# A change to a kernel

A Trainium2 kernel in raw Bass. Each change is traced through the code before it is run; then its result is given, and at the end why.

## The inputs

From the reference program:

~~~python
D_MODEL = 1024
BATCH = 1
SEQ = 512
DEPTH = 1
GRID_W = 64
CTX_LEN = 256
HEAD_DIM = 64
ATT_W = D_MODEL // 2
NA_HEADS = ATT_W // HEAD_DIM
NA_ROWS_MAX = 8
NA_COLS = 16
NA_QCOLS = 16
SG_W = D_MODEL // 4
SG_GROUPS = 4
SG_CHUNK = 128
CV_W = D_MODEL // 4
CV_GROUPS = 4
CV_KERNEL = 31
MIX_W = ATT_W + SG_W + CV_W
N_IN = 3 * ATT_W + 2 * SG_W + 2 * CV_W
D_FF = 256 * ((8 * D_MODEL // 3 + 255) // 256)
FFN_KERNEL = 3
EPS = 1e-6
NEG_INF = -1e30
ATT_HEADS = 8
ATT_WIDTH = ATT_HEADS * HEAD_DIM
CONV_GROUPS = 8
CONV_WIDTH = D_MODEL - ATT_WIDTH
CONV_K = 3
FFN_CONV_K = 3
D_FF_2 = 2816
Q_BLOCK = 128
RMS_EPS = 1e-6
IN_COLS = 3 * ATT_WIDTH + 3 * CONV_WIDTH + 2 * D_MODEL
IN_SPLITS = (ATT_WIDTH, 2 * ATT_WIDTH, 3 * ATT_WIDTH,
             3 * ATT_WIDTH + CONV_WIDTH, 3 * ATT_WIDTH + 2 * CONV_WIDTH,
             3 * ATT_WIDTH + 3 * CONV_WIDTH, 3 * ATT_WIDTH + 3 * CONV_WIDTH + D_MODEL)
_drawn_inputs = setup_inputs
def setup_inputs(seed=0):
    out = dict(first_inputs(seed))
    for name, value in second_inputs(seed + 1).items():
        if name != "x":
            out[name + "_2"] = value
    return out
def setup_inputs(seed=0):
    import zlib
    import numpy as np
    out = dict(_drawn_inputs(seed))
    spreads = {}
    factors = {'norm1_g': 2.992,
     'na_rpb': 4.91,
     'sg_norm_g': 6.116,
     'sg_norm_b': 8.0,
     'sg_b': 3.152,
     'cv_b': 8.0,
     'cv_norm_g': 18.297,
     'cv_norm_b': 40.027,
     'ffn_conv_b': 21.477,
     'norm2_g': 6.006}
    for name, (base, spread) in spreads.items():
        noise = np.random.default_rng([zlib.crc32(name.encode()), seed]).standard_normal(out[name].shape)
        drawn = base * np.exp(spread * noise) if base else spread * noise
        out[name] = __import__('jax').numpy.asarray(drawn.astype(out[name].dtype))
    for name, factor in factors.items():
        out[name] = (out[name] * factor).astype(out[name].dtype)
    return out
~~~

## The kernel

This version passes the check below. Parts that the changes do not touch are left out, as marked.

~~~python
from contextlib import ExitStack
import numpy as np
import concourse.bass as bass
from concourse import mybir
from concourse.alu_op_type import AluOpType as ALU
F32 = mybir.dt.float32
F32R = mybir.dt.float32r
ACT = mybir.ActivationFunctionType
AX = mybir.AxisListType
P = 128
D = 1024
KC = D // P
T = 512
TT = T // P
CTX = 256
CT = CTX // P
HD = 64
HEADS = 8
ATT = HEADS * HD
AC = ATT // P
SG = 256
SC = SG // P
CV = 256
CC = CV // P
TAPS = 31
PAD = TAPS // 2
DFF = 2816
FC = DFF // P
GRID_W = 64
ROWS = T // GRID_W
WIN = 16
SPAN = 32
GROUP = 8
CBLK = GRID_W // WIN
RPB_W = 31
WINDOW = WIN + (ROWS - 1) * RPB_W + SPAN
SPAN_START = [min(max(WIN * b - WIN // 2, 0), GRID_W - SPAN) for b in range(CBLK)]
SPAN_OFFS = sorted({SPAN_START[b] - WIN * b for b in range(CBLK)}, reverse=True)
SCALE = HD ** -0.5
EPS = 1e-6
NEG = -1e30
SLOT = 1024
COLUMN_SIZES = [
# ... lines 44 to 49 left out
COLUMNS = {}
# ... lines 51 to 54 left out
N_COLUMNS = _at
CONST_SIZES = [
# ... lines 57 to 59 left out
CONSTS = {}
# ... lines 61 to 64 left out
N_CONSTS = _at
class Queue:
    def __init__(self, engine, sem):
        self.engine, self.sem, self.count, self.waited = engine, sem, 0, {}
    def wait(self, *after):
        need = {}
        for sem, count in flat(after):
            if count > self.waited.get(sem.num, 0):
                self.waited[sem.num] = count
                need[sem.num] = (sem, count)
        for sem, count in need.values():
            self.engine.wait_ge(sem, count)
    def do(self, step, *after):
        self.wait(*after)
        self.count += 1
        step(self.engine).then_inc(self.sem, 1)
        return (self.sem, self.count)
    def load(self, counter, dst, src, *after):
        self.wait(*after)
        counter[1] += 16
        self.engine.dma_start(dst, src).then_inc(counter[0], 16)
        return (counter[0], counter[1])
def flat(marks):
    out = []
    for m in marks:
        if m is None:
            continue
        out += flat(m) if isinstance(m, list) else [m]
    return out
class Banks:
    def __init__(self, tensors, turning):
        self.tensors, self.free, self.turning, self.at = tensors, [None] * len(tensors), turning, -1
    def take(self):
        self.at = (self.at + 1) % self.turning
        return self.at
class WeightStream:
    RAW, SPLIT = 3, 3
    def __init__(self, order, pauses, raw, hi, lo, counters, sync, act, dve):
        self.pauses = list(pauses)
        self.order, self.raw, self.hi, self.lo, self.counters = order, raw, hi, lo, counters
        self.sync, self.act, self.dve, self.takers = sync, act, dve, {}
        self.raw_free, self.split_free = [None] * self.RAW, [None] * self.SPLIT
        self.arrived, self.ready = {}, {}
        self.loaded = self.prepared = self.n_split = self.next = self.used = 0
        for _ in range(self.RAW):
            self.load_next()
    def load_next(self):
        i = self.loaded
        if i < len(self.order):
            _, src, n, _ = self.order[i]
            slot = i % self.RAW
            dst = self.raw[:, slot, 0:n]
            if len(src.shape) == 3:
                dst = dst.rearrange("p (k n) -> p k n", k=src.shape[1])
            self.arrived[i] = self.sync.load(self.counters[slot], dst, src, self.raw_free[slot])
            self.loaded += 1
    def prepare_next(self):
# ... lines 122 to 137 left out
        self.load_next()
    def prepare_ahead(self):
        while (self.prepared < len(self.order) and self.n_split < self.used + self.SPLIT
               and self.prepared not in self.pauses[:1]):
            self.prepare_next()
    def resume(self):
        if self.prepared in self.pauses[:1]:
            self.pauses.pop(0)
            self.prepare_ahead()
    def next_tile(self, ahead=True):
        if ahead:
            self.prepare_ahead()
        while self.order[self.next][0] != "split":
            self.next += 1
        self.next += 1
        self.used += 1
        return self.ready[self.next - 1]
def two_blocks(nc, io, out):
    with ExitStack() as whole:
        def sb(stack, name, shape, dt=F32):
            return stack.enter_context(nc.sbuf_tensor(name, shape, dt))
        def counter(name):
            return [whole.enter_context(nc.semaphore(name)), 0]
        pe, act, dve, pool, sync = (
            Queue(engine, counter(f"s_{name}")[0])
            for name, engine in (("pe", nc.tensor), ("act", nc.scalar), ("dve", nc.vector), ("pool", nc.gpsimd),
                                 ("sync", nc.sync)))
        def everyone():
            return [(q.sem, q.count) for q in (pe, act, dve, pool)]
        x = sb(whole, "x_res", [P, KC, T])
        h_hi = sb(whole, "h_hi", [P, KC, T], F32R)
        h_lo = sb(whole, "h_lo", [P, KC, T], F32R)
        cols = sb(whole, "cols_sb", [P, N_COLUMNS])
        consts = sb(whole, "consts_sb", [P, N_CONSTS])
# ... lines 172 to 174 left out
        squares = sb(whole, "squares", [P, 2, T])
# ... lines 176 to 183 left out
        bank = [whole.enter_context(nc.psum_tensor(f"bank{b}", [P, T], F32)) for b in range(8)]
        banks = Banks(bank, 6)
        free = banks.free
        NORM_BANKS = (6, 7)
        def col(name, i=0):
            at = COLUMNS[name][0] + i
            return cols[:, at:at + 1]
        def cols_of(name):
            at, n = COLUMNS[name]
            return cols[:, at:at + n]
        def const(name):
            at, n = CONSTS[name]
            return consts[:, at:at + n]
        identity = const("identity")
        SIDE_BY_SIDE = 2
        def blocks_of(name):
            w = io[name]
            n_out, _, kc, _ = w.shape
            sizes = [kc] if kc <= KC else [8, 7, 7]
            return [[("split", w[o, :, sum(sizes[:i]):sum(sizes[:i + 1]), :], n * P, (sum(sizes[:i]), n))
                     for i, n in enumerate(sizes)] for o in range(n_out)]
        def wide_of(name):
            w = io[name]
            return [[("split", w[t, :, :, :], w.shape[2] * w.shape[3], (t * w.shape[2], w.shape[2]))]
                    for t in range(w.shape[0])]
        def in_turn(plans, extra=(), each=0):
            extra, order = list(extra), []
            for tile in (t for tiles in plans for t in tiles):
                order.append(tile)
                order += extra[:each]
                del extra[:each]
            return order + extra
# ... lines 216 to 223 left out
        for half in (range(AC, KC), range(AC)):
            order += [("split", io["w_out"][o, :, half[0]:half[-1] + 1, :], AC * P, (half[0], AC)) for o in range(KC)]
        pauses = [len(order) + 1]
        up = blocks_of("w_ffn_up")
        order += in_turn([up[i] for f in range(FC) for i in (f, FC + f)])
        order += in_turn(blocks_of("w_ffn_down"))
        pauses.append(len(order) + 1)
        order += in_turn(blocks_of("w_qk2") + wide_of("w_v2"))
        order += in_turn(blocks_of("w_conv3"))
        gates, atts, convs = blocks_of("w_gates2"), blocks_of("w_att2"), blocks_of("w_convb2")
        order += in_turn([p for o in range(KC) for p in (gates[o], gates[KC + o], atts[o], convs[o])])
        order += in_turn(blocks_of("w_out2"))
        pauses.append(len(order) + 1)
        up = blocks_of("w_up2")
        order += in_turn([up[i] for f in range(FC) for i in (f, FC + f)])
        order += in_turn(blocks_of("w_down2"))
        silu_c = sb(whole, "silu_c", [P, KC, 2])
        c_in = sync.load(counter("s_c"), silu_c[:, :, :], io["c_cols"])
        x_in = [act.load(counter(f"s_x{i}"), x[:, 2 * i:2 * i + 2, :], io["x"][:, 2 * i:2 * i + 2, :])
                for i in range(KC // 2)]
        cols_in = act.load(counter("s_cols"), cols[:, :], io["cols"])
        consts_in = act.load(counter("s_consts"), consts[:, :], io["consts"])
        stream = WeightStream(order, pauses, raw, w_hi, w_lo, [counter(f"s_raw{i}") for i in range(WeightStream.RAW)],
                              sync, act, dve)
        ones_set = dve.do(lambda e: e.memset(ones[:, :], 1.0))
        def product(e, dst, lhs_hi, lhs_lo, rhs_hi, rhs_lo, first, last):
            e.matmul(dst, lhs_hi, rhs_lo, start=first, stop=False)
            e.matmul(dst, lhs_lo, rhs_hi, start=False, stop=False)
            return e.matmul(dst, lhs_hi, rhs_hi, start=False, stop=last)
        def linear_steps(b, n_tiles, chunks, src_hi, src_lo, src_marks):
            first, last = min(chunks), max(chunks)
            for _ in range(n_tiles):
                s, w_marks, (k0, n) = stream.next_tile()
                for j in range(n):
                    k, w = k0 + j, slice(j * P, (j + 1) * P)
                    mark = pe.do(lambda e: product(e, bank[b][:, :], w_hi[:, s, w], w_lo[:, s, w], src_hi[:, k, :],
                                                   src_lo[:, k, :], k == first, k == last),
                                 w_marks, src_marks[k], free[b] if k == first else None)
                    if j == n - 1:
                        stream.split_free[s] = [mark]
                    yield
            return b, mark
        def finished(steps):
            while True:
                try:
                    next(steps)
                except StopIteration as end:
                    return end.value
        def linear(n_tiles, k_total, src_hi, src_lo, src_marks):
            return finished(linear_steps(banks.take(), n_tiles, range(k_total), src_hi, src_lo, src_marks))
        def linear_side_by_side(k_total, src_hi, src_lo, src_marks):
# ... lines 275 to 277 left out
            for k in range(k_total):
                w = slice(k * P, (k + 1) * P)
                for i, (s, w_marks, _) in enumerate(tiles):
                    b = out_banks[i]
                    marks[i] = pe.do(lambda e: product(e, bank[b][:, :], w_hi[:, s, w], w_lo[:, s, w], src_hi[:, k, :],
                                                       src_lo[:, k, :], k == 0, k == k_total - 1),
                                     w_marks, src_marks[k], free[b] if k == 0 else None)
            for i, (s, _, _) in enumerate(tiles):
                stream.split_free[s] = [marks[i]]
            return list(zip(out_banks, marks))
        def linears(n, k_total, src_hi, src_lo, src_marks):
            yield from linear_side_by_side(k_total, src_hi, src_lo, src_marks)
            for _ in range(n - SIDE_BY_SIDE):
                yield linear(1, k_total, src_hi, src_lo, src_marks)
        def split(value, mark, dst_hi, dst_lo, dst_free=None):
            hi = act.do(lambda e: e.activation(dst_hi, value, ACT.Copy), mark, dst_free)
            lo = dve.do(lambda e: e.tensor_tensor(dst_lo, value, dst_hi.bitcast(F32), ALU.subtract), mark, hi, dst_free)
            return [hi, lo]
        square_free, buffer_free = [None, None], [None, None]
        turn = {"norm": 0, "square": 0, "buffer": 0}
        class Norm:
            def __init__(self, n_tok, total=None):
                self.n_tok, self.total, self.total_mark = n_tok, total, everyone()
                self.waiting, self.seen, self.summed = None, 0, 0
                self.b = NORM_BANKS[turn["norm"] % 2]
                self.at = (turn["norm"] % 2) * TT
                turn["norm"] += 1
            def square(self, v, mark, scale=1.0):
                self.add_waiting()
                first, self.seen = self.seen == 0, self.seen + 1
                if self.total is not None and first:
                    self.total_mark = act.do(lambda e: e.activation(self.total, v, ACT.Square, scale=scale), mark,
                                             self.total_mark)
                    return
                i = turn["square"] % len(square_free)
                turn["square"] += 1
                m = act.do(lambda e: e.activation(squares[:, i, 0:self.n_tok], v, ACT.Square, scale=scale), mark,
                           square_free[i])
                self.waiting = (i, m)
            def add_waiting(self):
                if self.waiting is not None:
                    (i, m), self.waiting = self.waiting, None
                    part = squares[:, i, 0:self.n_tok]
                    if self.total is None:
                        self.sum_over_partitions(part, m, KC)
                        square_free[i] = [self.mark]
                    else:
                        self.total_mark = dve.do(lambda e: e.tensor_tensor(self.total, self.total, part, ALU.add), m,
                                                 self.total_mark)
                        square_free[i] = [self.total_mark]
            def sum_over_partitions(self, part, mark, parts):
                k, nt = self.summed, self.n_tok // P
                self.summed += 1
                def sums(e):
                    for t in range(nt):
                        mm = e.matmul(bank[self.b][:, t:t + 1], part[:, t * P:(t + 1) * P], ones[:, :],
                                      start=(k == 0 and t == 0), stop=(k == parts - 1 and t == nt - 1),
                                      skip_group_check=True)
                    return mm
                self.mark = pe.do(sums, mark, ones_set, free[self.b] if k == 0 else None)
            def end_of_sums(self):
                if self.total is not None and not self.summed:
                    self.sum_over_partitions(self.total, self.total_mark, 2)
                    (i, m), self.waiting = self.waiting, None
                    self.sum_over_partitions(squares[:, i, 0:self.n_tok], m, 2)
                    square_free[i] = [self.mark]
                self.add_waiting()
                stream.resume()
            def factors(self):
                self.end_of_sums()
                nt, b, at = self.n_tok // P, self.b, self.at
                s, f = std[:, at:at + nt], rstd[:, at:at + nt]
                root = act.do(lambda e: e.activation(s, bank[b][:, 0:nt], ACT.Sqrt, scale=1.0 / D, bias=col("eps")),
                              self.mark, cols_in)
                return f, [dve.do(lambda e: e.reciprocal(f, s), root), root]
            def finish(self):
                f, marks = self.factors()
                return self.b, spread(f, marks, self.b)
        def spread(f, marks, b):
            def mm(e):
                for t in range(f.shape[1]):
                    m = e.matmul(bank[b][:, t * P:(t + 1) * P], f[:, t:t + 1].to_broadcast([P, P]), identity,
                                 start=True, stop=True)
                return m
            return pe.do(mm, marks, consts_in)
        def apply_norm(factor_bank, factor_mark, chunk, chunk_marks, n_tok, a_of, b_of, params, dst_hi, dst_lo, dst_free):
            marks, factor = [], bank[factor_bank][:, 0:n_tok]
            lows, last = [], None
            for k in range(KC):
                i = turn["buffer"] % 2
                turn["buffer"] += 1
                src, v, n, a = chunk(k), exact[:, i, 0:n_tok], normed[:, i, 0:n_tok], a_of(k)
                if b_of is None:
                    last = dve.do(lambda e: e.scalar_tensor_tensor(out=v, in0=src, scalar=a, in1=factor, op0=ALU.mult,
                                                                   op1=ALU.mult),
                                  factor_mark, chunk_marks[k], params, buffer_free[i])
                    value, hi = last, act.do(lambda e: e.activation(dst_hi(k), v, ACT.Copy), last, dst_free)
                else:
                    last = dve.do(lambda e: e.tensor_tensor(n, src, factor, ALU.mult),
                                  factor_mark, chunk_marks[k], buffer_free[i])
                    value, hi = modulate(n, last, a, b_of(k), params, i, dst_hi(k), dst_free)
                lows.append((k, i, v, value, hi))
                while len(lows) > (1 if k < KC - 1 else 0):
                    marks.append(low_part(dst_hi, dst_lo, dst_free, *lows.pop(0)))
            free[factor_bank] = [last]
            return marks
        def modulate(n, mark, a, b, params, i, hi_k, dst_free):
            v = exact[:, i, 0:n.shape[-1]]
            value = pool.do(lambda e: e.tensor_scalar(v, n, a, b, ALU.mult, ALU.add), mark, params, buffer_free[i])
            return value, act.do(lambda e: e.activation(hi_k, as_read(n, hi_k), ACT.Identity, scale=a, bias=b),
                                 mark, params, dst_free)
        def low_part(dst_hi, dst_lo, dst_free, k, i, v, value, hi):
            lo = dve.do(lambda e: e.tensor_tensor(dst_lo(k), as_read(v, dst_lo(k)), dst_hi(k).bitcast(F32), ALU.subtract),
                        value, hi, dst_free)
            buffer_free[i] = [value, hi, lo]
            return [hi, lo]
        def as_read(a, like):
            return a if len(like.shape) == 2 else a.rearrange("p (r g c) -> p r g c", g=like.shape[2], c=like.shape[3])
        def flat_chunks(h):
            return lambda k: h[:, k, :]
        def causal_or_centred(src, y, w_col, w0, shifts, mark, y_free, bias=None):
            centre = shifts.index(0)
            w = col(w_col, w0 + centre)
# ... lines 401 to 414 left out
        mod_ctx = sb(ada, "mod_ctx", [P, 2 * KC])
        gain_ctx = sb(ada, "gain_ctx", [P, KC])
        mixer = ExitStack()
        k_loc = sb(mixer, "k_loc", [P, AC, T])
        q_loc = sb(mixer, "q_loc", [P, AC, T])
        k_ctx = sb(mixer, "k_ctx", [P, AC, CTX])
# ... lines 421 to 434 left out
        cv_scratch = sb(mixer, "cv_scratch", [P, CC, T])
# ... lines 436 to 438 left out
        xc = sb(context, "xc", [P, KC, CTX])
        hc_hi = sb(context, "hc_hi", [P, KC, CTX], F32R)
        hc_lo = sb(context, "hc_lo", [P, KC, CTX], F32R)
        silu_c_m = act.do(lambda e: e.activation(silu_c[:, :, :], silu_c[:, :, :], ACT.Silu), c_in)
        ada_marks, junk_free = {}, [None]
        def ada_turned(tile, what, mark):
            half, k = what
            def mm(e):
                for n in range(D // T):
                    m = e.matmul(bank[2 * half + n][0:2, :], silu_c[:, k, :], tile[:, n * T:(n + 1) * T],
                                 start=(k == 0), stop=(k == KC - 1))
                return m
            ada_marks[what] = pe.do(mm, mark, silu_c_m)
            return ada_marks[what]
        def turned_back(half, rows):
            copies = []
            for n, q in ((0, act), (1, dve)):
                src, dst = bank[2 * half + n][0:2, :], rows[0:2, n, :]
                step = (lambda e: e.activation(dst, src, ACT.Copy)) if q is act else (lambda e: e.tensor_copy(dst, src))
                copies.append(q.do(step, ada_marks[half, KC - 1]))
                free[2 * half + n] = [copies[n]]
            def mm(e):
                for j in range(KC):
                    m = e.transpose(bank[4][:, 2 * (half * KC + j):2 * (half * KC + j) + 2],
                                    rows[0:2, j // 4, j % 4 * P:(j % 4 + 1) * P], identity[0:2, 0:2])
                return m
            return pe.do(mm, copies, consts_in)
        cv_mark, cv_taps = [None] * CC, [0] * CC
        pads = [dve.do(lambda e: e.memset(cv_in[:, :, s], 0.0)) for s in (slice(0, PAD), slice(PAD + T, T + 2 * PAD))]
        def conv_taps(n):
            for c, q in ((0, dve), (1, pool)):
                for i in range(cv_taps[c], min(cv_taps[c] + n, TAPS) if cv_mark[c] else 0):
                    src, w, acc = cv_in[:, c, i:i + T], col("cv_w", c * TAPS + i), cv_acc[:, c, :]
                    if i and q is pool:
                        part = squares[:, i % 2, :]
                        m = pool.do(lambda e: e.tensor_scalar(part, src, w, 0.0, ALU.mult, ALU.add), cv_mark[c], square_free[i % 2])
                        cv_mark[c] = pool.do(lambda e: e.tensor_tensor(acc, acc, part, ALU.add), m)
                        square_free[i % 2] = [cv_mark[c]]
                        continue
                    if i == 0:
                        step = lambda e: e.tensor_scalar(acc, src, w, col("cv_b", c), ALU.mult, ALU.add)
                    else:
                        step = lambda e: e.scalar_tensor_tensor(out=acc, in0=src, scalar=w, in1=acc, op0=ALU.mult, op1=ALU.add)
                    cv_mark[c] = q.do(step, cv_mark[c], pads, cols_in)
                if cv_mark[c]:
                    cv_taps[c] = min(cv_taps[c] + n, TAPS)
        def ada_rows(tile, j, mark):
            ada_marks[j] = dve.do(lambda e: e.tensor_tensor_reduce(
                out=ada_products[:, :], in0=tile, in1=silu_row[:, :], scale=1.0, scalar=0.0, op0=ALU.mult, op1=ALU.add,
                accum_out=mod_raw[:, j:j + 1]), mark, silu_row_m, junk_free[0])
            junk_free[0] = ada_marks[j]
            conv_taps(1)
            return ada_marks[j]
        stream.takers = {"ada_turned": ada_turned, "ada_rows": ada_rows}
        norm1 = Norm(T, exact[:, 0, :])
        for k in range(KC):
            norm1.square(x[:, k, :], x_in[k // 2])
            stream.prepare_next()
        for _ in range(2):
            stream.prepare_next()
# ... lines 499 to 515 left out
        xc_in = pool.load(counter("s_xc"), xc[:, :, :], io["ctx"])
# ... lines 517 to 526 left out
        gain_x = dve.do(lambda e: e.scalar_tensor_tensor(out=gain_ctx[:, :], in0=mod_ctx[:, KC:2 * KC], scalar=1.0,
                                                         in1=cols_of("norm1_g"), op0=ALU.add, op1=ALU.mult), mod_x)
        for _ in range(SIDE_BY_SIDE):
            stream.prepare_next()
        def grid_of(a):
            return a.rearrange("p (g r c) -> p r g c", r=ROWS, c=GROUP)
        def rows_of(a):
            return a.rearrange("p (r g c) -> p r g c", r=ROWS, c=GROUP)
        h_marks, lows = [], []
        dst_hi, dst_lo = lambda k: grid_of(h_hi[:, k, :]), lambda k: grid_of(h_lo[:, k, :])
        for k in range(KC):
            value, hi = modulate(x_normed[k], x_normed_marks[k], gain[:, k:k + 1], mod[:, k:k + 1], gain_m, k % 2,
                                 dst_hi(k), None)
            h_marks.append(low_part(dst_hi, dst_lo, None, k, k % 2, exact[:, k % 2, :], value, hi))
        silu_row_m = act.do(lambda e: e.activation(silu_row[:, :], silu_row[:, :], ACT.Silu), row_in)
        cv_products = linears(2 * CC, KC, h_hi, h_lo, h_marks)
        for c in range(CC):
            (ba, ma), (bg, mg) = next(cv_products), next(cv_products)
            dst = cv_in[:, c, PAD:PAD + T]
            sig = act.do(lambda e: e.activation(rows_of(dst), grid_of(bank[bg][:, :]), ACT.Sigmoid), mg)
            cv_mark[c] = dve.do(lambda e: e.tensor_tensor(rows_of(dst), grid_of(bank[ba][:, :]), rows_of(dst), ALU.mult),
                                ma, sig)
            free[bg], free[ba] = [sig], [cv_mark[c]]
            if c == 0:
                norm_ctx = Norm(CTX, cv_scratch[:, 0, 0:CTX])
                for k in range(KC):
                    norm_ctx.square(xc[:, k, :], xc_in)
        stream.prepare_ahead()
        r, m = norm_ctx.finish()
        hc_marks = apply_norm(r, m, lambda k: xc[:, k, :], [xc_in] * KC, CTX, lambda k: gain_ctx[:, k:k + 1],
                              lambda k: mod_ctx[:, k:k + 1], gain_x, flat_chunks(hc_hi), flat_chunks(hc_lo), None)
        sg_vT, sg_vT_marks = cv_scratch, []
        for c in range(SC):
            b, m = linear(1, KC, h_hi, h_lo, h_marks)
            sg_vT_marks.append(act.do(lambda e: e.activation(rows_of(sg_vT[:, c, :]), grid_of(bank[b][:, :]),
                                                             ACT.Gelu_apprx_tanh), m))
            free[b] = [sg_vT_marks[c]]
            conv_taps(1)
        sg_u = []
        for c in range(SC):
            b, m = linear(1, KC, h_hi, h_lo, h_marks)
            sg_u.append(act.do(lambda e: e.activation(rows_of(sg_out[:, c, :]), grid_of(bank[b][:, :]),
                                                      ACT.Gelu_apprx_tanh), m))
            free[b] = [sg_u[c]]
            conv_taps(1)
        sg_v_ready, before = [], None
        for t in range(TT):
            v, b = sg_v[:, t, :], banks.take()
            def turn_over(e):
                for c in range(SC):
                    m = e.transpose(bank[b][:, c * P:(c + 1) * P], sg_vT[:, c, t * P:(t + 1) * P], identity)
                return m
            m = pe.do(turn_over, sg_vT_marks, consts_in, free[b])
            m = act.do(lambda e: e.activation(v, bank[b][:, 0:SG], ACT.Copy, accum_out=stats[:, 0:1]), m, before)
            free[b] = [m]
            m = dve.do(lambda e: e.tensor_scalar(stats[:, 1:2], stats[:, 0:1], 1.0 / SG, None, ALU.mult), m)
            m = dve.do(lambda e: e.tensor_scalar(v, v, stats[:, 1:2], None, ALU.subtract), m)
            m = act.do(lambda e: e.activation(sg_square[:, :], v, ACT.Square, accum_out=stats[:, 2:3]), m)
            m = act.do(lambda e: e.activation(stats[:, 3:4], stats[:, 2:3], ACT.Sqrt, scale=1.0 / SG, bias=col("eps")), m)
            m = dve.do(lambda e: e.reciprocal(stats[:, 4:5], stats[:, 3:4]), m)
            m = dve.do(lambda e: e.scalar_tensor_tensor(out=v, in0=v, scalar=stats[:, 4:5], in1=sg_norm_g, op0=ALU.mult,
# ... lines 588 to 590 left out
        q_marks, k_marks, kc_marks = [None] * AC, [None] * AC, [None] * AC
# ... lines 592 to 594 left out
            def mm(e):
                for rhs_hi, rhs_lo, dst in ((h_hi, h_lo, bank[b][:, :]), (hc_hi, hc_lo, bank[bc][:, 0:CTX])):
                    for k in range(KC):
                        w = slice(k * P, (k + 1) * P)
                        m = product(e, dst, w_hi[:, s, w], w_lo[:, s, w], rhs_hi[:, k, :], rhs_lo[:, k, :], k == 0, k == KC - 1)
                return m
# ... lines 601 to 612 left out
                def mm(e):
                    for j in range(n):
                        k, w = k0 + j, slice(j * ATT, (j + 1) * ATT)
                        m = product(e, bank[vb[t]][:, :], own_hi[:, k, tok], own_lo[:, k, tok], w_hi[:, s, w],
                                    w_lo[:, s, w], k == 0, k == KC - 1)
                    return m
# ... lines 619 to 632 left out
        biased = sb(attention, "biased", [P, len(SPAN_OFFS), HEADS, SPAN // GROUP, ROWS, GROUP])
        rel_in = sync.load(counter("s_rel"), rel[:, :, :], io["rel_rows"], handed)
        sg_done = []
        for c in range(SC):
            b = banks.take()
            def mix(e):
                for t in range(TT):
                    for g in (2 * c, 2 * c + 1):
                        p0 = (g % 2) * 64
                        m = e.matmul(bank[b][p0:p0 + 64, t * P:(t + 1) * P], sg_v[:, t, g * 64:(g + 1) * 64],
                                     sg_wT[:, g, :], start=True, stop=True)
                return m
            m = pe.do(mix, sg_v_ready, sg_in, free[b])
            mixed = bank[b][:, :].rearrange("p (t q) -> p t q", t=TT)
            bias = sg_b[:, c, :].unsqueeze(1).to_broadcast([P, TT, P])
            m = dve.do(lambda e: e.tensor_tensor(mixed, mixed, bias, ALU.add), m)
            m = dve.do(lambda e: e.tensor_tensor(sg_out[:, c, :], bank[b][:, :], sg_out[:, c, :], ALU.mult), m, sg_u[c])
            free[b] = [m]
            sg_done.append(m)
        def take_queries(c, b, m):
            q_marks[c] = act.do(lambda e: e.activation(q_loc[:, c, :], bank[b][:, :], ACT.Copy, scale=SCALE), m)
            free[b] = [q_marks[c]]
        b, m = linear(1, KC, h_hi, h_lo, h_marks)
        take_queries(0, b, m)
        conv_taps(TAPS)
        bias_in = {}
        for h in range(HEADS):
            for v, off in enumerate(SPAN_OFFS):
# ... lines 661 to 663 left out
                rows = bass.AP(rows.tensor, rows.offset, [rows.ap[0], [RPB_W, ROWS], [GROUP, SPAN // GROUP], [1, GROUP]])
                bias_in[v, h] = pool.do(lambda e: e.tensor_tensor(
                    biased[:, v, h, :, :, :].rearrange("p g r c -> p r g c"), rows, hidden, ALU.add),
                    rel_in, consts_in, handed)
        mix_marks = [None] * KC
        probs, probs_t = normed, exact
# ... lines 670 to 675 left out
        def add_gated(o, b, m, gate_at):
            g = mod[:, gate_at + o:gate_at + o + 1]
            x_marks[o] = dve.do(lambda e: e.scalar_tensor_tensor(
                out=x[:, o, :], in0=bank[b][:, :], scalar=g, in1=x[:, o, :], op0=ALU.mult, op1=ALU.add),
                m, mod_rest, x_marks[o])
            free[b] = [x_marks[o]]
        x_marks = [None] * KC
# ... lines 683 to 734 left out
        def scores(i):
# ... lines 736 to 739 left out
            S = bank[u]
            local = S[:, 0:ROWS * SPAN]
            def mm(e):
                e.matmul(local, q, kl, start=True, stop=True)
                return e.matmul(S[:, ROWS * SPAN:T], q, k_ctx[part, c, :], start=True, stop=True)
# ... lines 745 to 754 left out
        def turn_over(i):
            u = i % 2
            B = bank[2 + u]
            def mm(e):
                for n in range(T // P):
                    m = e.transpose(B[:, n * P:(n + 1) * P], probs[:, u, n * P:(n + 1) * P], identity)
                return m
            m = pe.do(mm, normalised[i], free[2 + u])
            probs_free[u] = [m]
            copied[i] = act.do(lambda e: e.activation(probs_t[:, u, :], B[:, :], ACT.Copy), m, probs_t_free[u])
            free[2 + u] = [copied[i]]
# ... lines 766 to 771 left out
            def mm(e):
                for n, v in enumerate(values):
                    m = e.matmul(bank[ob][p0:p0 + HD, b * P:(b + 1) * P], v[:, h * HD:(h + 1) * HD],
                                 probs_t[:, u, n * P:(n + 1) * P], start=(n == 0), stop=(n == len(values) - 1))
                return m
# ... lines 777 to 861 left out
        NZ = sum(T - P * j for j in range(TT))
# ... lines 863 to 881 left out
                def mm(e):
                    for j in range(n):
                        k, w, tok = k0 + j, slice(j * ATT, (j + 1) * ATT), slice(t * P, (t + 1) * P)
                        m = product(e, bank[vb[t]][:, :], h_hi[:, k, tok], h_lo[:, k, tok], w_hi[:, s, w], w_lo[:, s, w],
                                    k == 0, k == KC - 1)
                    return m
# ... lines 888 to 893 left out
        VALUES_BANK, BETWEEN_BANK = NORM_BANKS
# ... lines 895 to 898 left out
                def own_product():
                    return finished(linear_steps(BETWEEN_BANK, 1, range(KC), h_hi, h_lo, h_marks))
# ... lines 901 to 915 left out
        DIAG = [slice(j * P, (j + 1) * P) for j in range(TT)]
        OFF_AT = [T, T + 3 * P, T + 5 * P]
        def off(j, q_from, q_to=TT):
            return slice(OFF_AT[j] + (q_from - j - 1) * P, OFF_AT[j] + (q_to - j - 1) * P)
        PARTS = [(0, slice(0, T), 0), (1, slice(T, T + 3 * P), 0), (1, slice(T + 5 * P, NZ), 3 * P), (2, slice(T + 3 * P, T + 5 * P), 0)]
        def where(columns):
            for n, part, at in PARTS:
                if part.start <= columns.start and columns.stop <= part.stop:
                    return n, slice(columns.start - part.start + at, columns.stop - part.start + at)
# ... lines 925 to 929 left out
            def mm(e):
                for j in range(TT):
                    keys = k2[part, c, j * P:(j + 1) * P]
                    m = e.matmul(bank[0][:, DIAG[j]], keys, q2[part, c, j * P:(j + 1) * P], start=True, stop=True)
                    if j < TT - 1:
                        n, at = where(off(j, j + 1))
                        m = e.matmul(bank[n][:, at], keys, q2[part, c, (j + 1) * P:T], start=True, stop=True)
                return m
# ... lines 938 to 950 left out
        def stick_logarithm(h):
            ss = sp[:, h % 2, :]
            ln_ready[h] = act.do(lambda e: e.activation(ss, ss, ACT.Ln, bias=col("one")), exp_ready[h])
        def stick_softplus(h):
            zz, ss, v = z[:, h % 3, :], sp[:, h % 2, :], h % 2
            m = dve.do(lambda e: e.scalar_tensor_tensor(out=ss, in0=zz, scalar=0.0, in1=ss, op0=ALU.max, op1=ALU.add), ln_ready[h])
            hi = dve.do(lambda e: e.tensor_copy(sp_hi[:, v, :], ss), m, split_sp_free[v])
            lo = dve.do(lambda e: e.tensor_tensor(sp_lo[:, v, :], ss, sp_hi[:, v, :].bitcast(F32), ALU.subtract), hi)
            sp_free[h % 2] = [lo]
            z_ready[h] = [hi, lo]
        def stick_weights(h):
            u, v = h % 3, h % 2
            def add_up(e, dst, minus_what, columns, first, last):
                e.matmul(dst, minus_what, sp_hi[:, v, columns], start=first, stop=False)
                return e.matmul(dst, minus_what, sp_lo[:, v, columns], start=False, stop=last)
# ... lines 966 to 988 left out
            def mm(e):
                for j in range(TT):
                    v = v2[:, j, h * HD:(h + 1) * HD]
                    m = e.matmul(bank[ob][p0:p0 + HD, DIAG[j]], v, z[:, u, DIAG[j]], start=(j == 0), stop=(j == TT - 1),
                                 skip_group_check=True)
                    if j < TT - 1:
                        m = e.matmul(bank[ob][p0:p0 + HD, (j + 1) * P:T], v, z[:, u, off(j, j + 1)], start=False,
                                     stop=False, skip_group_check=True)
                return m
# ... lines 998 to 1020 left out
        merge = ExitStack()
# ... lines 1022 to 1025 left out
        for o in range(KC):
# ... lines 1027 to 1036 left out
            free[ga], free[gc], free[ya], free[yc] = [sa], [sc], [pa], [pc]
            both = dve.do(lambda e: e.tensor_tensor(u, u, y, ALU.add), pa, pc)
            m_marks[o] = split(u, both, m_hi[:, o, :], m_lo[:, o, :], handed)
            work_free[i] = [m_marks[o]]
        def normed_into_x(y_buf, products, gain_name, y_free, next_norm):
            norm, y_marks, marks = Norm(T, exact[:, 0, :]), [], []
            for o, (b, m) in enumerate(products):
                norm.square(bank[b][:, :], m)
                y_marks.append(act.do(lambda e: e.activation(y_buf[:, o, :], bank[b][:, :], ACT.Copy), m, y_free))
                free[b] = [y_marks[o]]
            r, m = norm.finish()
            for k in range(KC):
                y, g = y_buf[:, k, :], col(gain_name, k)
                n = dve.do(lambda e: e.scalar_tensor_tensor(out=y, in0=y, scalar=g, in1=bank[r][:, :], op0=ALU.mult,
                                                            op1=ALU.mult), m, y_marks[k])
                marks.append((pool if k % 2 else dve).do(
                    lambda e: e.tensor_tensor(x[:, k, :], x[:, k, :], y, ALU.add), n, x_marks[k]))
                if next_norm:
                    next_norm.square(x[:, k, :], marks[k])
            free[r] = [n]
            return marks
        y_buf = sb(merge, "y_buf", [P, KC, T])
        norm4 = Norm(T)
        x_marks = normed_into_x(y_buf, linears(KC, KC, m_hi, m_lo, m_marks), "norm_mix_post_2", handed, norm4)
        merge.close()
        branch.close()
        buffer_free[:] = [everyone(), everyone()]
        r, m = norm4.finish()
        h_marks = apply_norm(r, m, lambda k: x[:, k, :], x_marks, T, lambda k: col("norm_ffn_pre_2", k), None, None,
                             flat_chunks(h_hi), flat_chunks(h_lo), (pe.sem, pe.count))
        ffn = ExitStack()
        a_hi = sb(ffn, "a2_hi", [P, FC, T], F32R)
        a_lo = sb(ffn, "a2_lo", [P, FC, T], F32R)
        y_buf = sb(ffn, "y2_buf", [P, KC, T])
        handed = everyone()
        work_free = [[handed], [handed]]
        products = linears(2 * FC, KC, h_hi, h_lo, h_marks)
        for f in range(FC):
# ... lines 1075 to 1082 left out
            work_free[f % 2] = [a_marks[f], m]
        x_marks = normed_into_x(y_buf, (linear(3, FC, a_hi, a_lo, a_marks) for _ in range(KC)), "norm_ffn_post_2",
                                handed, None)
        ffn.close()
        done = counter("s_out")
        for i in range(KC // 2):
            stored = sync.load(done, out[:, 2 * i:2 * i + 2, :], x[:, 2 * i:2 * i + 2, :], x_marks[2 * i + 1])
        sync.wait(stored)
def columns(v):
    return v.reshape(-1, P).T
def tap_columns(w):
    return w.T.reshape(-1, P, w.shape[0]).transpose(1, 0, 2).reshape(P, -1)
def by_feature(v):
    return v.T.reshape(-1, P, v.shape[0]).transpose(1, 0, 2)
def blocks(w):
    k, n = w.shape
    return w.reshape(k // P, P, n // P, P).transpose(2, 1, 0, 3)
def wide(w):
    k, n = w.shape
    per = SLOT // n
    return w.reshape(k // P // per, per, P, n).transpose(0, 2, 1, 3)
def row_and_column(p):
    return p // GROUP % ROWS, p // (GROUP * ROWS) * GROUP + p % GROUP
# ... lines 1106 to 1163 left out
def kernel(**inputs):
    import concourse.bacc as bacc
    from concourse.bass_utils import run_bass_kernel_spmd
    arrays = laid_out({name: np.asarray(v) for name, v in inputs.items()})
    nc = bacc.Bacc("TRN2", target_bir_lowering=False, num_devices=1)
    io = {name: nc.dram_tensor(f"in_{name}", a.shape, mybir.dt.from_np(a.dtype), kind="ExternalInput").ap()
          for name, a in arrays.items()}
    out = nc.dram_tensor("out_x", (P, KC, T), F32, kind="ExternalOutput").ap()
    two_blocks(nc, io, out)
    result = run_bass_kernel_spmd(nc, [{f"in_{name}": a for name, a in arrays.items()}], core_ids=[0])
    got = result.results[0]["out_x"]
    return np.ascontiguousarray(got.transpose(2, 1, 0).reshape(1, T, D))
~~~

## The check

Each version is built for the chip and then run in the instruction-level simulator with its race detector on. The run must end, and the outputs must be finite and agree with the reference within bounds. A version can fail by a data race, a semaphore race, a deadlock, NaN or inf, wrong values, a read of memory that it has not written, or a refusal by the build. The simulator fills memory that was never written with NaN and refuses most reads of bytes that still belong to an earlier tile.

## Change 1, to the kernel above

~~~diff
--- before.py
+++ after.py
@@ -239,12 +239,12 @@
         order += in_turn(blocks_of("w_down2"))
         silu_c = sb(whole, "silu_c", [P, KC, 2])
         c_in = sync.load(counter("s_c"), silu_c[:, :, :], io["c_cols"])
-        x_in = [act.load(counter(f"s_x{i}"), x[:, 2 * i:2 * i + 2, :], io["x"][:, 2 * i:2 * i + 2, :])
-                for i in range(KC // 2)]
-        cols_in = act.load(counter("s_cols"), cols[:, :], io["cols"])
-        consts_in = act.load(counter("s_consts"), consts[:, :], io["consts"])
         stream = WeightStream(order, pauses, raw, w_hi, w_lo, [counter(f"s_raw{i}") for i in range(WeightStream.RAW)],
                               sync, act, dve)
+        x_in = [sync.load(counter(f"s_x{i}"), x[:, 2 * i:2 * i + 2, :], io["x"][:, 2 * i:2 * i + 2, :])
+                for i in range(KC // 2)]
+        cols_in = sync.load(counter("s_cols"), cols[:, :], io["cols"])
+        consts_in = sync.load(counter("s_consts"), consts[:, :], io["consts"])
         ones_set = dve.do(lambda e: e.memset(ones[:, :], 1.0))
         def product(e, dst, lhs_hi, lhs_lo, rhs_hi, rhs_lo, first, last):
             e.matmul(dst, lhs_hi, rhs_lo, start=first, stop=False)
@@ -296,16 +296,19 @@
         square_free, buffer_free = [None, None], [None, None]
         turn = {"norm": 0, "square": 0, "buffer": 0}
         class Norm:
-            def __init__(self, n_tok, total=None):
+            def __init__(self, n_tok, total=None, pairs=None):
                 self.n_tok, self.total, self.total_mark = n_tok, total, everyone()
+                self.pairs, self.pair_free, self.pair = pairs, [everyone()] * 4, []
                 self.waiting, self.seen, self.summed = None, 0, 0
                 self.b = NORM_BANKS[turn["norm"] % 2]
                 self.at = (turn["norm"] % 2) * TT
                 turn["norm"] += 1
             def square(self, v, mark, scale=1.0):
+                if self.pairs is not None:
+                    return self.square_of_pair(v, mark)
                 self.add_waiting()
                 first, self.seen = self.seen == 0, self.seen + 1
-                if self.total is not None and first:
+                if first:
                     self.total_mark = act.do(lambda e: e.activation(self.total, v, ACT.Square, scale=scale), mark,
                                              self.total_mark)
                     return
@@ -314,17 +317,22 @@
                 m = act.do(lambda e: e.activation(squares[:, i, 0:self.n_tok], v, ACT.Square, scale=scale), mark,
                            square_free[i])
                 self.waiting = (i, m)
+            def square_of_pair(self, v, mark):
+                i, self.seen = self.seen % 4, self.seen + 1
+                self.pair.append(act.do(lambda e: e.activation(self.pairs[:, i, :], v, ACT.Square), mark, self.pair_free[i]))
+                if i % 2:
+                    one, other = self.pairs[:, i - 1, :], self.pairs[:, i, :]
+                    m = pool.do(lambda e: e.tensor_tensor(one, one, other, ALU.add), self.pair)
+                    self.sum_over_partitions(one, m, KC // 2)
+                    self.pair_free[i - 1] = self.pair_free[i] = [self.mark]
+                    self.pair = []
             def add_waiting(self):
                 if self.waiting is not None:
                     (i, m), self.waiting = self.waiting, None
                     part = squares[:, i, 0:self.n_tok]
-                    if self.total is None:
-                        self.sum_over_partitions(part, m, KC)
-                        square_free[i] = [self.mark]
-                    else:
-                        self.total_mark = dve.do(lambda e: e.tensor_tensor(self.total, self.total, part, ALU.add), m,
-                                                 self.total_mark)
-                        square_free[i] = [self.total_mark]
+                    self.total_mark = dve.do(lambda e: e.tensor_tensor(self.total, self.total, part, ALU.add), m,
+                                             self.total_mark)
+                    square_free[i] = [self.total_mark]
             def sum_over_partitions(self, part, mark, parts):
                 k, nt = self.summed, self.n_tok // P
                 self.summed += 1
@@ -336,12 +344,11 @@
                     return mm
                 self.mark = pe.do(sums, mark, ones_set, free[self.b] if k == 0 else None)
             def end_of_sums(self):
-                if self.total is not None and not self.summed:
+                if self.pairs is None and not self.summed:
                     self.sum_over_partitions(self.total, self.total_mark, 2)
                     (i, m), self.waiting = self.waiting, None
                     self.sum_over_partitions(squares[:, i, 0:self.n_tok], m, 2)
                     square_free[i] = [self.mark]
-                self.add_waiting()
                 stream.resume()
             def factors(self):
                 self.end_of_sums()
@@ -463,17 +470,16 @@
                                     rows[0:2, j // 4, j % 4 * P:(j % 4 + 1) * P], identity[0:2, 0:2])
                 return m
             return pe.do(mm, copies, consts_in)
-        cv_mark, cv_taps = [None] * CC, [0] * CC
+        cv_mark, cv_taps, taps_done = [None] * CC, [0] * CC, [None]
         pads = [dve.do(lambda e: e.memset(cv_in[:, :, s], 0.0)) for s in (slice(0, PAD), slice(PAD + T, T + 2 * PAD))]
         def conv_taps(n):
             for c, q in ((0, dve), (1, pool)):
                 for i in range(cv_taps[c], min(cv_taps[c] + n, TAPS) if cv_mark[c] else 0):
                     src, w, acc = cv_in[:, c, i:i + T], col("cv_w", c * TAPS + i), cv_acc[:, c, :]
                     if i and q is pool:
-                        part = squares[:, i % 2, :]
-                        m = pool.do(lambda e: e.tensor_scalar(part, src, w, 0.0, ALU.mult, ALU.add), cv_mark[c], square_free[i % 2])
-                        cv_mark[c] = pool.do(lambda e: e.tensor_tensor(acc, acc, part, ALU.add), m)
-                        square_free[i % 2] = [cv_mark[c]]
+                        part = q_loc[:, 2 + i % 2, :]
+                        m = pool.do(lambda e: e.tensor_scalar(part, src, w, 0.0, ALU.mult, ALU.add), cv_mark[c])
+                        cv_mark[c] = taps_done[0] = pool.do(lambda e: e.tensor_tensor(acc, acc, part, ALU.add), m)
                         continue
                     if i == 0:
                         step = lambda e: e.tensor_scalar(acc, src, w, col("cv_b", c), ALU.mult, ALU.add)
@@ -548,13 +554,10 @@
                                 ma, sig)
             free[bg], free[ba] = [sig], [cv_mark[c]]
             if c == 0:
-                norm_ctx = Norm(CTX, cv_scratch[:, 0, 0:CTX])
+                stream.prepare_ahead()
+                norm_ctx = Norm(CTX, k_ctx[:, 0, :])
                 for k in range(KC):
                     norm_ctx.square(xc[:, k, :], xc_in)
-        stream.prepare_ahead()
-        r, m = norm_ctx.finish()
-        hc_marks = apply_norm(r, m, lambda k: xc[:, k, :], [xc_in] * KC, CTX, lambda k: gain_ctx[:, k:k + 1],
-                              lambda k: mod_ctx[:, k:k + 1], gain_x, flat_chunks(hc_hi), flat_chunks(hc_lo), None)
         sg_vT, sg_vT_marks = cv_scratch, []
         for c in range(SC):
             b, m = linear(1, KC, h_hi, h_lo, h_marks)
@@ -562,6 +565,11 @@
                                                              ACT.Gelu_apprx_tanh), m))
             free[b] = [sg_vT_marks[c]]
             conv_taps(1)
+            if c == 0:
+                stream.prepare_ahead()
+                r, m = norm_ctx.finish()
+                hc_marks = apply_norm(r, m, lambda k: xc[:, k, :], [xc_in] * KC, CTX, lambda k: gain_ctx[:, k:k + 1],
+                                      lambda k: mod_ctx[:, k:k + 1], gain_x, flat_chunks(hc_hi), flat_chunks(hc_lo), None)
         sg_u = []
         for c in range(SC):
             b, m = linear(1, KC, h_hi, h_lo, h_marks)
@@ -650,7 +658,8 @@
             free[b] = [m]
             sg_done.append(m)
         def take_queries(c, b, m):
-            q_marks[c] = act.do(lambda e: e.activation(q_loc[:, c, :], bank[b][:, :], ACT.Copy, scale=SCALE), m)
+            q_marks[c] = act.do(lambda e: e.activation(q_loc[:, c, :], bank[b][:, :], ACT.Copy, scale=SCALE), m,
+                                taps_done)
             free[b] = [q_marks[c]]
         b, m = linear(1, KC, h_hi, h_lo, h_marks)
         take_queries(0, b, m)
@@ -1049,14 +1058,14 @@
                 y, g = y_buf[:, k, :], col(gain_name, k)
                 n = dve.do(lambda e: e.scalar_tensor_tensor(out=y, in0=y, scalar=g, in1=bank[r][:, :], op0=ALU.mult,
                                                             op1=ALU.mult), m, y_marks[k])
-                marks.append((pool if k % 2 else dve).do(
+                marks.append((pool if k % 3 == 1 else dve).do(
                     lambda e: e.tensor_tensor(x[:, k, :], x[:, k, :], y, ALU.add), n, x_marks[k]))
                 if next_norm:
                     next_norm.square(x[:, k, :], marks[k])
             free[r] = [n]
             return marks
         y_buf = sb(merge, "y_buf", [P, KC, T])
-        norm4 = Norm(T)
+        norm4 = Norm(T, pairs=sb(merge, "square_pairs", [P, 4, T]))
         x_marks = normed_into_x(y_buf, linears(KC, KC, m_hi, m_lo, m_marks), "norm_mix_post_2", handed, norm4)
         merge.close()
         branch.close()
~~~

### Trace

1. The hunks, in order.
 - (a) The `x`, `cols` and `consts` loads move from the ACT queue to the sync queue and are issued after the `WeightStream` constructor. Each keeps its own semaphore.
 - (b) `Norm` gains `pairs`, `pair_free` and `pair`. The path with neither total nor pairs is removed from `square` and `add_waiting`.
 - (c) `square_of_pair` is new: ACT squares, a Pool add, and PE sums into the norm bank.
 - (d) `end_of_sums` loses its trailing `add_waiting`.
 - (e) The Pool taps in `conv_taps` use `q_loc[:, 2 + i % 2, :]` instead of `squares`. `taps_done` is new, and `take_queries` waits on it.
 - (f) `norm_ctx` accumulates in `k_ctx[:, 0, :]`. Its finish and `apply_norm` move after the first `sg_vT` chunk, and `prepare_ahead` moves too.
 - (g) The residual add in `normed_into_x` goes to Pool when `k % 3 == 1`. `norm4` gets `square_pairs` [P, 4, T], 8 KiB per partition.

2. Hunk (a). Could a sync load stall behind a blocked raw load? The constructor issues three loads with `raw_free` equal to `None`, so none waits. The `x`, `cols` and `consts` loads follow without waits. Readers wait on `x_in[k // 2]`, `cols_in` and `consts_in`, each on its own counter at 16. This closes.

3. Hunks (b) and (d). For a norm with a total, square 0 goes to `total`, squares 1 to 6 are added on DVE, and square 7 stays in `waiting`. `end_of_sums` then sums `total` and that last square with `parts` 2 and sets `waiting` to `None`, so the dropped call had nothing left to do. Any `Norm` built in the left-out lines with neither total nor pairs would break, but the printed lines show none.

4. Hunk (c), run by hand for `norm4`. For k=0 and 1, slots 0 and 1 are squared after `everyone()`. Pool adds slot 1 into slot 0, waiting on both ACT marks through `self.pair`, and PE sums slot 0 with `k` 0 and `start` at t=0. The next pair uses slots 2 and 3. For k=4 and 5 the slots are 0 and 1 again, and ACT waits for `pair_free`, the PE mark. That mark follows the Pool add, so it covers the Pool read of slot 1. The last trip is the fourth sum, `k` 3 against `parts` 4, with `stop` at t=3. Pool touches SBUF only; the Trainium skill bars it from PSUM. `norm4` is built before the inner `norm`, so their banks alternate between 6 and 7. `everyone()` in `pair_free` covers earlier engine work on the new buffer's bytes. Closed.

5. Hunk (e). Part `i` is written after `cv_mark[1]`, which is the add of part `i-1`, so the slot's previous reader, the add of `i-2`, is done. The first such write follows `cv_mark[1]`, set by DVE after PE products that waited on every entry of `h_marks`. Reads of the normed input by Pool and ACT are inside those marks, whichever buffer it occupies. Can the queries overwrite a live part? `take_queries(0, ...)` writes chunk 0, not 2 or 3. `conv_taps(TAPS)` comes next, so a later call for chunk 2 or 3 sees the final `taps_done[0]`. The other uses of `q_loc` are in left-out lines. Closed on what is printed.

6. Hunk (f). `k_ctx[:, 0, :]` is [P, 256], matching `n_tok` 256. Moving the total off `cv_scratch` matters, because `sg_vT[:, 0, :]` is now written before the norm finishes; no overlap remains. The pending last square sits in `squares` during the first `sg_vT` product, and the tap loop no longer writes there. Bank 7 is outside the six turning banks. Writers of `k_ctx` with real keys come after products that read `hc_hi`, which depend on the norm's sums. `prepare_ahead` at c == 0 may run `ada_rows` and `conv_taps(1)`. `cv_mark[1]` is still `None` then, so only chunk 0 taps run, and that chunk is complete. Every wait names a mark already issued, so no cycle forms. Closed.

7. Hunk (g). Before, odd k went to Pool and even k to DVE; now k = 1, 4, 7 go to Pool and k = 0, 2, 3, 5, 6 to DVE. Does every consumer of `x` still wait for both halves of what it reads? `apply_norm` and `next_norm.square` wait per chunk: `chunk_marks[k]` and `marks[k]`. The final store does not: `out[:, 2 * i:2 * i + 2, :], x[:, 2 * i:2 * i + 2, :], x_marks[2 * i + 1]` waits on the odd chunk's mark alone.
 - i=0: `x_marks[1]` is a Pool mark. That add waited on `n` for k=1, a later DVE count than the add for k=0. Covered.
 - i=1: chunks 2 and 3 are both on DVE, and the count for 3 exceeds that for 2. Covered.
 - i=2: chunk 4 is added by Pool, chunk 5 by DVE. The wait is a DVE count.
 - i=3: chunk 7 is on Pool, after `n` for k=7, which follows the DVE add of 6. Covered.

8. Is the i=2 case closed by another path? The DVE add for k=5 waits on `n` for k=5 and the previous `x_marks[5]`. That `n` waits on the norm's spread mark and `y_marks[5]`, an ACT mark. Each k writes its own slice of `y_buf`, so DVE never waits on Pool's k=4 add. `next_norm` is `None` in this last call, so no square reads chunk 4 either. Sync's earlier Pool wait is for k=1, a lower count than k=4. The Pool wait for k=7 is issued only at i=3, after this store. Nothing orders Pool's write of `x[:, 4, :]` before the DMA's read of `x[:, 4:6, :]`. The Trainium skill describes the engines as independent processors that synchronise only through semaphores.

9. Weighing. The new buffers, pair sums and moved norm hold on the printed lines. The uncovered store of chunk 4 is present in every build, whatever the timing, and a race detector should see it even if Pool finishes early. The forecast is a data race between the Pool residual add of chunk 4 and the output DMA.

Verdict before the run: it fails with a data race (chance of passing: 4 in 100).

### Result

The version failed with a data race.

~~~text
RaceCondition: Single-core race (core 0)
READ(x_res) without proper synchronization with prior op WRITE(x_res) which is Pool instruction #128, but this READ is only synchronized with Pool instructions through #127. The current op is SDMA packets on HWDGE queue of SP (qSPDynamicHW) engines 0,1,2,3,4,5,6,7,8,9,10,11,12,13,14,15 (#296 on engine 0).
Prior Instruction I-11843 :  PL TensorTensor wait:S[s_pool]>=115 out=[dt.float32@x_res_set+2048:[[4096, 128], [1, 512]]] in=[dt.float32@x_res_set+2048:[[4096, 128], [1, 512]], dt.float32@y2_buf_set+2048:[[4096, 128], [1, 512]]] op=AluOpType.add  update:S[s_pool]++1
Current Instruction I-11859 :  SP DMACopy wait:S[s_dve]>=1018 out=[dt.float32@out_x_set+2048:[[4096, 128], [1, 1024]]] in=[dt.float32@x_res_set+2048:[[4096, 128], [1, 1024]]] queue=qSPDynamicHW mode=Copy oob_is_err=True cce_op=AluOpType.bypass single_packet=False ant_dge_precooked=True  update:S[s_out]+=16
~~~

## Trying a fix

Steps 7 and 8 found this: Pool #128, I-11843, writes `x_res` at offset 2048, chunk 4, and I-11859, the store for i=2, waits only for `s_dve` at 1018, the mark of chunk 5. The store must wait for both marks of its pair; the other consumers wait per chunk.

~~~diff
--- before.py
+++ after.py
@@ -1096,5 +1096,5 @@
         done = counter("s_out")
         for i in range(KC // 2):
-            stored = sync.load(done, out[:, 2 * i:2 * i + 2, :], x[:, 2 * i:2 * i + 2, :], x_marks[2 * i + 1])
+            stored = sync.load(done, out[:, 2 * i:2 * i + 2, :], x[:, 2 * i:2 * i + 2, :], x_marks[2 * i:2 * i + 2])
         sync.wait(stored)
 def columns(v):
~~~

`flat` accepts the list slice, so the i=2 store waits for the Pool mark of chunk 4 and the DVE mark of chunk 5. Both marks are issued before the store, so no cycle forms, and no buffer or count changes. The detector stopped near the end of the program, so most earlier hunks have already passed it. What remains is the value comparison, a semaphore race on the output, or a fault in left-out lines. Chance of passing: 92 in 100.

The patched version passed the check.

The pass confirms that waiting for both marks of a pair closes the race. The patched version was not run on a chip. The patch cures the fault: the i=2 store gains the missing Pool wait, and at the other three the added mark was already covered. It gives up only the overlap of that store with the Pool add of chunk 4. No hunk was tested alone.

## Why change 1 failed

A mark of one engine covers another engine's write only if it comes after that write, directly or through a wait. Before the change `k % 2` put every odd chunk on Pool, and the odd add waited for an `n` that DVE issued after the even add. The Trainium skill's architecture page calls unsynced concurrent access a real hazard, so a chip is exposed too; whether stale bytes are stored depends on timing.

The trace in hindsight. Step 8 decided it, after step 7 listed the four stores.

Step 6 is false in part. It says of `prepare_ahead` at c == 0 that "`cv_mark[1]` is still `None` then". That holds only in the loop that fills `cv_mark`. The moved call in the `sg_vT` loop runs after both entries are set, so any `ada_rows` that it reaches can run chunk 1's Pool taps. Those taps write `q_loc`, not `squares`, so no fault follows.

Steps 3, 5 and 6 rest partly on left-out lines. The patched version keeps those hunks and passed, which settles their doubts for the simulator only.

To carry over. When a change redistributes per-chunk work between engines, recheck each later wait that uses one chunk's mark to cover a pair. It holds only if the instruction that gives the mark comes after the other chunk's write, directly or through waits, or if another wait already orders the reader after that write.
